# A change to a kernel

A Trainium2 kernel in raw Bass for eight cores. Each change is traced through the code before it is run; then its result is given, and at the end why.

## The inputs

From the reference program:

~~~python
D_MODEL = 1024
BATCH = 1
SEQ = 1024
DEPTH = 1
SSM_EXPAND = 2
SSM_D_INNER = SSM_EXPAND * D_MODEL
SSM_HEAD_DIM = 64
SSM_HEADS = SSM_D_INNER // SSM_HEAD_DIM
SSM_GROUPS = 8
SSM_STATE = 128
SSM_CONV = 4
SSM_CHUNK = 256
SSM_XBC = SSM_D_INNER + 2 * SSM_GROUPS * SSM_STATE
SC_WIDTH = D_MODEL
SC_CONV = 3
D_IN_PROJ = SSM_D_INNER + SSM_XBC + SSM_HEADS + 4 * SC_WIDTH
SPLIT_Z = SSM_D_INNER
SPLIT_XBC = SPLIT_Z + SSM_XBC
SPLIT_DT = SPLIT_XBC + SSM_HEADS
SPLIT_SCB = SPLIT_DT + SC_WIDTH
SPLIT_SCC = SPLIT_SCB + SC_WIDTH
SPLIT_SCX = SPLIT_SCC + SC_WIDTH
N_BRANCH = 2
DN_ALPHA = (2 * DEPTH) ** 0.25
DN_BETA = (8 * DEPTH) ** -0.25
LN_EPS = 1e-5
RMS_EPS = 1e-5
DT_MIN = 1e-3
DT_MAX = 1e-1
kernel_name = "hybrid_ssd_shortconv_gated_merge"
_drawn_inputs = setup_inputs
def setup_inputs(seed: int = 0) -> dict:
    key = jax.random.key(seed)
    ks = jax.random.split(key, 20)
    f32 = jnp.float32
    nrm = lambda k, shape, sc: jax.random.normal(k, shape, f32) * sc
    u_dt = jax.random.uniform(ks[7], (DEPTH, SSM_HEADS), f32)
    dt0 = jnp.exp(u_dt * (math.log(DT_MAX) - math.log(DT_MIN)) + math.log(DT_MIN))
    dt_bias = dt0 + jnp.log(-jnp.expm1(-dt0))
    return {
        "x": nrm(ks[0], (BATCH, SEQ, D_MODEL), 1.0),
        "c": nrm(ks[1], (BATCH, D_MODEL), 1.0),
        "w_mod": nrm(ks[2], (DEPTH, D_MODEL, 3 * D_MODEL), 0.5 * D_MODEL ** -0.5),
        "b_mod": nrm(ks[3], (DEPTH, 3 * D_MODEL), 0.01),
        "w_in": nrm(ks[4], (DEPTH, D_MODEL, D_IN_PROJ), D_MODEL ** -0.5),
        "conv_ssm_w": nrm(ks[5], (DEPTH, SSM_CONV, SSM_XBC), SSM_CONV ** -0.5),
        "conv_ssm_b": nrm(ks[6], (DEPTH, SSM_XBC), 0.01),
        "dt_bias": dt_bias,
        "a_log": jnp.log(jax.random.uniform(ks[8], (DEPTH, SSM_HEADS), f32, 1.0, 16.0)),
        "d_skip": 1.0 + nrm(ks[9], (DEPTH, SSM_HEADS), 0.1),
        "ssm_norm_w": 1.0 + nrm(ks[10], (DEPTH, SSM_D_INNER), 0.1),
        "conv_sc_w": nrm(ks[11], (DEPTH, SC_CONV, SC_WIDTH), SC_CONV ** -0.5),
        "w_branch_a": nrm(ks[12], (DEPTH, SSM_D_INNER, D_MODEL), DN_BETA * SSM_D_INNER ** -0.5),
        "w_branch_b": nrm(ks[13], (DEPTH, SC_WIDTH, D_MODEL), DN_BETA * SC_WIDTH ** -0.5),
        "w_gate": nrm(ks[14], (DEPTH, D_MODEL, N_BRANCH * D_MODEL), D_MODEL ** -0.5),
        "b_gate": nrm(ks[15], (DEPTH, N_BRANCH * D_MODEL), 0.01),
        "w_out": nrm(ks[16], (DEPTH, D_MODEL, D_MODEL), DN_BETA * D_MODEL ** -0.5),
        "ln_g": 1.0 + nrm(ks[17], (DEPTH, D_MODEL), 0.1),
        "ln_b": nrm(ks[18], (DEPTH, D_MODEL), 0.01),
    }
def setup_inputs(seed=0):
    import zlib
    import numpy as np
    out = dict(_drawn_inputs(seed))
    spreads = {}
    factors = {'b_mod': 8.0,
     'conv_ssm_b': 8.0,
     'd_skip': 8.0,
     'ssm_norm_w': 6.386,
     'b_gate': 30.065,
     'ln_b': 5.848}
    for name, (base, spread) in spreads.items():
        noise = np.random.default_rng([zlib.crc32(name.encode()), seed]).standard_normal(out[name].shape)
        drawn = base * np.exp(spread * noise) if base else spread * noise
        out[name] = __import__('jax').numpy.asarray(drawn.astype(out[name].dtype))
    for name, factor in factors.items():
        out[name] = (out[name] * factor).astype(out[name].dtype)
    return out
~~~

## The kernel

This version passes the check below. Parts that the changes do not touch are left out, as marked.

~~~python
import numpy as np
import concourse.bass as bass
from concourse import mybir
F32 = mybir.dt.float32
F32R = mybir.dt.float32r
ALU = mybir.AluOpType
ACT = mybir.ActivationFunctionType
N_CORES = 8
P = 128
SEQ = 1024
D = 1024
KT = D // P
CH = SEQ // P
OWN = SEQ - P
HALF = 512
INNER = 2 * D
GROUPS = 8
GW = INNER // GROUPS
HEADS = 32
HPG = HEADS // GROUPS
HD = INNER // HEADS
HALO = 4
WIN = P + HALO
LN_EPS = 1e-5
RMS_EPS = 1e-5
ALPHA = 2.0 ** 0.25
X_COL = INNER
B_COL = X_COL + INNER
C_COL = B_COL + GROUPS * P
DT_COL = C_COL + GROUPS * P
SCB_COL = DT_COL + HEADS
SCC_COL = SCB_COL + D
SCX_COL = SCC_COL + D
SCG_COL = SCX_COL + D
CONV_W = 0
CONV_B = CONV_W + 4 * 32
SC_W = CONV_B + 32
B_MOD = SC_W + 3 * 8
NORM_W = B_MOD + 16
C_VEC = NORM_W + 16
MASK = C_VEC + 8
N_PAR = MASK + CH
R_DTB, R_ALOG, R_DSKIP, R_GATE = 0, HEADS, 2 * HEADS, 3 * HEADS
R_MOD = R_GATE + 2 * D
R_LNG = R_MOD + D
R_LNB = R_LNG + D
N_ROWS = R_LNB + D
RAW, RING = 3, 5
TAIL_RAW = 4
AHEAD = RING - 1
CV = 2
QUARTERS = 4
QT = KT // QUARTERS
X_BY_SCALAR = 6
MOD_RING = 2
WIN_RING = 3
LO_PARTS = 2
LO_COLS = HALF // LO_PARTS
# ... lines 59 to 86 left out
WINDOWS = ("C", "SCC", "SCX")
N_UNITS = {"first": 2, "P": 1, "Z": 4, "SG": 4, "SB": 4, "GT": 4,
           "WB": 2, "WA": 1, "WO": 2}
WHOLE = ("WB", "WO")
N_TFILLS = {"dt": 2, "dtT": 1, "decay": 1, "T": 2, "A": 1, "state": 1, "y": 1, "yT": 1, "qT": 1, "mT": 1, "gate": 2}
N_OFILLS = {"C": 1, "SCC": 1, "SCX": 1, "Z": 1, "SG": 1, "SB": 1, "GT": 1, "WB": 1, "WA": 1, "WO": 1}
def numbered():
    unit, tfill, ofill = {}, {}, {}
    n = t = o = 0
    for job in schedule():
        unit[job], tfill[job], ofill[job] = n, t, o
        n += N_UNITS.get(job[0], 0)
        t += N_TFILLS.get(job[0], 0)
        if job[0] in ("WB", "WO") and job[1] % 2:
            ofill[job] = ofill[(job[0], job[1] - 1)]
        else:
            o += N_OFILLS.get(job[0], 0)
    return unit, tfill, ofill, n
def tile_kind(i):
    return divmod(i, 3)
def conv_tile(i):
    g, r = tile_kind(i)
    return 16 + g if r == 0 else 2 * g + r - 1
def build(nc, x, par_in, rows_in, w_mod, w_mod_gate, w_dt, w_units, w_windows, out):
# ... lines 111 to 114 left out
    def lo_by_vector(n):
        return n in vector_units
    def slot_before(n):
        return max(m for m in range(n % RING, n, RING) if m not in whole_units)
    def split_count(n):
        return sum(m not in whole_units for m in range(n + 1))
    def lo_value(n):
        return sum(lo_by_vector(m) == lo_by_vector(n) and m not in whole_units for m in range(n + 1))
    top = [1152]
    def place(name, shape, dt=F32, at=None):
        size = (4 * int(np.prod(shape[1:])) + 31) // 32 * 32
        where = top[0] if at is None else at
        if at is None:
            top[0] += size
        return nc.alloc_sbuf_tensor_at(name, shape, dt, offset=where)
    u2 = place("u2", [P, 2, KT, SEQ], F32R)
    u_at = top[0] - 64 * 1024
    w_sc = place("w_sc", [P, 2, QUARTERS, KT // 2, HALF], at=u_at)
    raw = place("raw", [P, RAW, 1024])
    w_hi = place("w_hi", [P, RING, 1024], F32R)
    w_lo = place("w_lo", [P, RING, 1024], F32R)
    w_win = place("w_win", [P, WIN_RING, 1024])
    u_win = place("u_win", [P, KT, WIN])
    cv_at = top[0]
    cv = place("cv", [P, CV, SEQ])
    bt_at = top[0]
    bt = place("bt", [P, CH, P])
    xw_at = top[0]
    xw = place("xw", [P, CH, GW])
    xt_at = top[0]
    xt = place("xt", [P, CH, D])
# ... lines 146 to 149 left out
    acc_g = place("acc_g", [P, D], at=xt_at + 24576)
    v_sc = place("v_sc", [P, KT, P], at=xt_at + 28672)
    h_f = place("h_f", [P, KT, P])
    acc_m = place("acc_m", [P, QUARTERS, HALF], at=cv_at + 4096)
    mod_at = top[0]
    wm = place("wm", [P, MOD_RING, D])
    bg_row = place("bg_row", [P, HALF])
# ... lines 157 to 166 left out
    wdt_raw = place("wdt_raw", [P, KT, HEADS], at=xw_at)
    wdt = place("wdt", [P, KT, 2 * HEADS], F32R, at=xw_at + 1024)
    dt_raw = place("dt_raw", [2 * HEADS, SEQ], at=xw_at + 3072)
    uf = place("uf", [P, 2, HALF], at=cv_at)
    st = place("st", [P, GW])
    dx = place("dx", [P, GW])
    cbm = place("cbm", [P, P])
# ... lines 174 to 177 left out
    ident = place("ident", [P, P])
# ... lines 179 to 181 left out
    ones = place("ones", [P, P])
    par = place("par", [P, N_PAR])
# ... lines 184 to 193 left out
    shift = place("shift", [P, KT])
    scale1 = place("scale1", [P, KT])
    stats = place("stats", [P, 2, 2, 6])
    mv = place("mv", [P, CH, 2])
    rstd = place("rstd", [P, CH])
    shift_x = place("shift_x", [P, CH], at=xw_at + 7424)
# ... lines 200 to 211 left out
    lng_b = place("lng_b", [P, D], at=u_at + 20480)
    lnb_b = place("lnb_b", [P, D], at=u_at + 28672)
    pair = [nc.alloc_psum_tensor(f"pair{k}", [P, SEQ], F32) for k in range(2)]
    tb = [nc.alloc_psum_tensor(f"tb{k}", [P, HALF], F32) for k in range(2)]
    ow = [nc.alloc_psum_tensor(f"ow{k}", [P, HALF], F32) for k in range(2)]
    x_order = [0, 2, 4, 6, 1, 3, 5, *range(7, 2 * KT)]
    u_order = [0, 2, 1, 3, *range(4, 2 * KT)]
    x_ring = [f for f in x_order if f >= 4]
    u_by_vector = (2 * KT - 2, 2 * KT - 1)
    def x_bank(f):
        return (pair[f // 2][:, HALF * (f % 2):HALF * (f % 2 + 1)] if f < 4 else
                (tb[0][:], tb[1][:], ow[0][:])[x_ring.index(f) % 3])
    S = nc.alloc_semaphore
    consts = S("consts")
    par_in_s, heads_in, wdt_in = S("par_in"), S("heads_in"), S("wdt_in")
# ... lines 227 to 230 left out
    uwin_s, uwin_ready = S("u_window_copied"), S("u_window_masked")
# ... lines 232 to 234 left out
    t_filled, t_free = S("t_filled"), [S("t_free0"), S("t_free1")]
    o_free = [S("o_free0"), S("o_free1")]
    ln_s, var_s, root_s, rstd_s = S("ln_steps"), S("variance_and_eps"), S("inverse_root"), S("rstd_ready")
    xn_act, xn_vec = S("x_normed_act"), S("x_normed_vec")
    sc_in = [S(f"w_sc_in{k}") for k in range(2 * QUARTERS)]
    mod_s, mod_sum, mod_ready, gate_s = S("mod_steps"), S("mod_summed"), S("mod_ready"), S("gate_steps")
    x_filled, uf_s, uhi_s, ulo_s, um_s = S("x_filled"), S("u_written"), S("u_hi"), S("u_lo"), S("u_masked")
    ulo_vec, um_vec = S("u_lo_by_vector"), S("u_masked_by_vector")
    tap_s, conv_s, silu_s = S("first_tap"), S("taps_added"), S("tile_ready")
# ... lines 244 to 254 left out
    GT_ORDER = [i for kind, i in jobs if kind == "GT"]
# ... lines 256 to 258 left out
    def raw_slot(n):
        m = n - tail
        if m < 0:
            return n % RAW
        turn = m % (RAW + TAIL_RAW)
        return RAW + turn if turn < TAIL_RAW else (tail - RAW + turn - TAIL_RAW) % RAW
    def raw_loads(n):
        return sum(raw_slot(m) == raw_slot(n) for m in range(n + 1))
    def raw_unit(n):
        slot = raw_slot(n)
        if slot < RAW:
            return raw[:, slot, :].rearrange("p (j c) -> p j c", j=2)
        return raw_tail[:, 2 * (slot - RAW):2 * (slot - RAW) + 2, 0:HALF]
    def hi_unit(n):
        return w_hi[:, n % RING, :].rearrange("p (j c) -> p j c", j=2)
    def lo_unit(n):
        return w_lo[:, n % RING, :].rearrange("p (j c) -> p j c", j=2)
    def last_unit(job):
        return unit[job] + N_UNITS[job[0]] - 1
    def wait_used(eng, job):
        eng.wait_ge(used, last_unit(job) + 1)
    def wait_window(eng, job):
        eng.wait_ge(win_used, win_count(job) + 1)
    def wait_t(eng, t):
        eng.wait_ge(t_filled, t + 1)
    def wait_t_read(eng, t):
        eng.wait_ge(t_free[t % 2], t // 2 + 1)
    def wait_o_read(eng, o):
        eng.wait_ge(o_free[o % 2], o // 2 + 1)
    def wait_lo(eng, n):
        eng.wait_ge(lo_vec if lo_by_vector(n) else lo_pool, lo_value(n))
    def u_lo_value(f):
        upto = u_order[:u_order.index(f) + 1]
        return sum((m in u_by_vector) == (f in u_by_vector) for m in upto)
    def wait_u_lo(eng, f):
        eng.wait_ge(ulo_vec if f in u_by_vector else ulo_s, u_lo_value(f))
    def wait_u(eng, f):
        eng.wait_ge(um_vec if f in u_by_vector else um_s, u_lo_value(f))
    def u_lo(tensor_tensor, eng, p, done, masked):
        f = u_order[p]
        kt, t = divmod(f, 2)
        hs = slice(HALF * t, HALF * (t + 1))
        tensor_tensor(u2[:, 1, kt, hs], uf[:, p % 2, :], u2[:, 0, kt, hs], ALU.subtract).then_inc(done, 1)
        eng.wait_ge(done, u_lo_value(f))
        ends = u2[:, :, kt, hs].rearrange("p a (c n) -> p a c n", c=4)[:, :, :, P - HALO:P]
        mask = par[:, MASK + 4 * t:MASK + 4 * t + 4].unsqueeze(2).unsqueeze(1).broadcast_to([P, 2, 4, HALO])
        tensor_tensor(ends, ends, mask, ALU.mult).then_inc(masked, 1)
    def bg_of(k):
        return bg_last if k == len(GT_ORDER) - 1 else bg_row
    def heads_of(row, g, n=HPG, h0=0):
        return row[:, HPG * g + h0:HPG * g + h0 + n]
    with nc.Block() as block:
        @block.sync
        def _(sp):
            def load_gate_mod(m):
                if m >= MOD_RING:
                    sp.wait_ge(gate_s, m - MOD_RING + 1)
                if m < KT:
                    sp.dma_start(wm[:, m % MOD_RING, :], w_mod_gate[m]).then_inc(mod_in[m % MOD_RING], 16)
                else:
                    sp.dma_start(wm[0:1, m % MOD_RING, :], rows_in[0:1, R_MOD:R_MOD + D]).then_inc(mod_in[m % MOD_RING], 16)
            def load_unit(n):
                if tail <= n < tail + TAIL_RAW:
                    wait_used(sp, ("P", 3 * GROUPS - 1))
                elif n >= RAW:
                    before = n - (RAW + TAIL_RAW if n >= tail else RAW)
                    if before in whole_units:
                        sp.wait_ge(used, before + 1)
                    else:
                        wait_lo(sp, before)
                sp.dma_start(raw_unit(n), w_units[n].rearrange("p (j c) -> p j c", j=2)).then_inc(raw_in[raw_slot(n)], 16)
            def load_x(first, end):
                for c in range(first, end):
                    sp.dma_start(xt[:, c, :], x[P * c:P * (c + 1), :]).then_inc(x_in[c], 16)
            def load_quarter(qd):
                for h in range(2):
                    sp.dma_start(w_sc[:, h, qd, :, :], w_mod[qd, h]).then_inc(sc_in[2 * qd + h], 16)
            sp.dma_start(par[:], par_in).then_inc(par_in_s, 16)
            load_x(0, CH // 2)
            load_quarter(0)
            load_unit(0)
            load_x(4, 5)
            load_unit(1)
            load_x(5, CH)
            for qd in range(1, QUARTERS):
                load_quarter(qd)
            sp.dma_start(wdt_raw[:], w_dt).then_inc(wdt_in, 16)
            sp.dma_start(heads_row[:], rows_in[0:1, 0:R_GATE].partition_broadcast(P).rearrange("p a d -> p (a d)")
                         ).then_inc(heads_in, 16)
            def load_window(job):
                k = win_count(job)
                if k >= WIN_RING:
                    sp.wait_ge(win_used, k - WIN_RING + 1)
                sp.dma_start(w_win[:, k % WIN_RING, :], w_windows[k]).then_inc(win_in[k % WIN_RING], 16)
            gt_loaded = [0]
            def load_gate_bias():
                k = gt_loaded[0]
                gt_loaded[0] += 1
                if k == len(GT_ORDER) - 1:
                    sp.wait_ge(gate_s, KT + 1)
                elif k:
                    wait_o_read(sp, ofill[("GT", GT_ORDER[k - 1])])
                sp.dma_start(bg_of(k)[:],
                             rows_in[0:1, R_GATE + HALF * GT_ORDER[k]:R_GATE + HALF * (GT_ORDER[k] + 1)]
                             .partition_broadcast(P).rearrange("p a d -> p (a d)")).then_inc(bg_in, 16)
# ... lines 364 to 392 left out
        def _(act):
            a_ = nc.scalar
            split = [0]
            def split_hi(upto):
                while split[0] <= min(upto, n_units - 1):
                    n = split[0]
                    split[0] += 1
                    if n in whole_units:
                        continue
                    act.wait_ge(raw_in[raw_slot(n)], 16 * raw_loads(n))
                    if n >= RING:
                        act.wait_ge(used, slot_before(n) + 1)
                    a_.copy(hi_unit(n), raw_unit(n)).then_inc(hi_done, 1)
            def normalise(c):
                act.wait_ge(rstd_s, c // (CH // 2) + 1)
                a_.activation(xt[:, c, :], xt[:, c, :], ACT.Identity, bias=shift_x[:, c:c + 1],
                              scale=rstd[:, c:c + 1]).then_inc(xn_act, 1)
            def u_fill(p):
                f = u_order[p]
                kt, t = divmod(f, 2)
                act.wait_ge(x_filled, x_order.index(f) + 1)
                act.wait_ge(mod_ready, 2 * (kt // QT + 1))
                if p >= 2:
                    wait_u_lo(act, u_order[p - 2])
                    if u_order[p - 2] % 2:
                        act.wait_ge(uwin_s, sum(m % 2 for m in u_order[:p - 1]))
                a_.activation(uf[:, p % 2, :], x_bank(f), ACT.Identity, bias=shift[:, kt:kt + 1],
                              scale=scale1[:, kt:kt + 1]).then_inc(uf_s, 1)
                act.wait_ge(uf_s, p + 1)
                a_.copy(u2[:, 0, kt, HALF * t:HALF * (t + 1)], uf[:, p % 2, :]).then_inc(uhi_s, 1)
                if t:
                    a_.copy(u_win[:, kt, :], uf[:, p % 2, HALF - WIN:HALF]).then_inc(uwin_s, 1)
            for c in range(CH // 2):
                normalise(c)
            split_hi(1)
            for p in range(2):
                u_fill(p)
            for c in range(CH // 2, X_BY_SCALAR):
                normalise(c)
            unit_after = {8: 2, 10: 3, 15: 4}
            for p in range(2, 2 * KT):
                u_fill(p)
                if p in unit_after:
                    split_hi(unit_after[p])
                if p == 13:
                    act.wait_ge(wdt_in, 16)
                    a_.copy(wdt[:, :, 0:HEADS], wdt_raw[:]).then_inc(wdt_hi_s, 1)
            for job in jobs:
                kind, i = job
# ... lines 442 to 446 left out
                elif kind == "dt":
                    act.wait_ge(heads_in, 16)
                    a_.activation(exp_a[:], heads_row[:, R_ALOG:R_ALOG + HEADS], ACT.Exp).then_inc(exp_a_s, 1)
                    for k in range(2):
                        wait_t(act, t + k)
# ... lines 452 to 531 left out
        def _(pool):
# ... lines 533 to 544 left out
            def split_lo(n):
                pool.wait_ge(hi_done, split_count(n))
                for j in range(2):
                    for h in range(LO_PARTS):
                        cs = slice(LO_COLS * h, LO_COLS * (h + 1))
                        last = g_.tensor_tensor(lo_unit(n)[:, j, cs], raw_unit(n)[:, j, cs], hi_unit(n)[:, j, cs],
                                                ALU.subtract)
                last.then_inc(lo_pool, 1)
            roots = [0]
            def inverse_root(out, var, scale, eps, root, done):
                roots[0] += 1
                g_.tensor_scalar(ms[:, 0:root], var, scale, eps, ALU.mult, ALU.add).then_inc(var_s, 1)
                pool.wait_ge(var_s, roots[0])
                g_.tensor_tensor(out, ms[:, 0:root], mhalf[:, 0:root], ALU.pow).then_inc(done, 1)
            def x_rstd(half):
                cs = slice(CH // 2 * half, CH // 2 * (half + 1))
                pool.wait_ge(ln_s, 3 * CH // 2 * (half + 1))
                inverse_root(rstd[:, cs], mv[:, cs, 1], 1.0, LN_EPS, CH // 2, root_s)
            def y_root(g):
                pool.wait_ge(sq_s, g + 1)
                inverse_root(y_rstd[:, g:g + 1], sq[:, g:g + 1], 1.0 / GW, RMS_EPS, 1, y_rstd_s)
            pool.wait_ge(par_in_s, 16)
            x_rstd(0)
            for n in range(2):
                split_lo(n)
            x_rstd(1)
            for p, f in enumerate(u_order):
                if f not in u_by_vector:
                    pool.wait_ge(uhi_s, p + 1)
                    u_lo(g_.tensor_tensor, pool, p, ulo_s, um_s)
                if f == 13:
                    pool.wait_ge(wdt_hi_s, 1)
                    g_.tensor_tensor(wdt[:, :, HEADS:2 * HEADS], wdt_raw[:], wdt[:, :, 0:HEADS], ALU.subtract
                                     ).then_inc(wdt_lo_s, 1)
# ... lines 579 to 582 left out
            for n in range(2, n_units):
# ... lines 584 to 587 left out
                if n in am_at:
                    g = am_at[n]
                    pool.wait_ge(dts, 13)
                    wait_t(pool, tfill[("decay", 0)])
                    if g:
                        wait_t(pool, tfill[("A", g - 1)])
                    for am, a_own in ((am_hi, a_hi), (am_lo, a_lo)):
                        g_.tensor_tensor(am[:], tri[:].unsqueeze(1).broadcast_to([P, HPG, P]),
# ... lines 596 to 600 left out
        def _(dve):
            v = nc.vector
            dve.wait_ge(par_in_s, 16)
            def x_rstd(half):
                cs = slice(CH // 2 * half, CH // 2 * (half + 1))
                dve.wait_ge(root_s, half + 1)
                v.scalar_tensor_tensor(out=shift_x[:, cs], in0=mv[:, cs, 0], scalar=-1.0, in1=rstd[:, cs],
                                       op0=ALU.mult, op1=ALU.mult).then_inc(rstd_s, 1)
            def x_stats(c):
                dve.wait_ge(x_in[c], 16)
                if c >= 2:
                    dve.wait_ge(ln_s, 3 * (c - 1))
                for k in range(2):
                    v.bn_stats(stats[:, c % 2, k, :], xt[:, c, HALF * k:HALF * (k + 1)]).then_inc(ln_s, 1)
                dve.wait_ge(ln_s, 3 * c + 2)
                v.bn_aggr(mv[:, c, :], stats[:, c % 2, :, :].rearrange("p a b -> p (a b)")).then_inc(ln_s, 1)
            def add_mod(qd, k):
                h, j = divmod(k, KT // 2)
                acc, rows, c_k = acc_m[:, qd, :], w_sc[:, h, qd, j, :], par[:, C_VEC + k:C_VEC + k + 1]
                if j == 0:
                    dve.wait_ge(sc_in[2 * qd + h], 16)
                if k == 0:
                    v.tensor_scalar(acc, rows, c_k, None, ALU.mult).then_inc(mod_s, 1)
                else:
                    dve.wait_ge(mod_s, KT * qd + k)
                    v.scalar_tensor_tensor(out=acc, in0=rows, scalar=c_k, in1=acc, op0=ALU.mult, op1=ALU.add
                                           ).then_inc(mod_s, 1)
            def add_gate_mod(m):
                dve.wait_ge(mod_in[m % MOD_RING], 16 * (m // MOD_RING + 1))
                rows = wm[:, m % MOD_RING, :]
                if m:
                    dve.wait_ge(gate_s, m)
                if m == 0:
                    v.tensor_scalar(acc_g[:], rows, par[:, C_VEC:C_VEC + 1], None, ALU.mult).then_inc(gate_s, 1)
                elif m < KT:
                    v.scalar_tensor_tensor(out=acc_g[:], in0=rows, scalar=par[:, C_VEC + m:C_VEC + m + 1], in1=acc_g[:],
                                           op0=ALU.mult, op1=ALU.add).then_inc(gate_s, 1)
                else:
                    v.tensor_tensor(acc_g[0:1, :], acc_g[0:1, :], rows[0:1, :], ALU.add).then_inc(gate_s, 1)
            def split_lo(n):
                dve.wait_ge(hi_done, split_count(n))
                v.tensor_tensor(lo_unit(n), raw_unit(n), hi_unit(n), ALU.subtract).then_inc(lo_vec, 1)
            def mod_columns(qd):
                kts, c0 = slice(QT * qd, QT * (qd + 1)), 2 * QT * qd
                dve.wait_ge(mod_sum, qd + 1)
                v.tensor_tensor(shift[:, kts], ow[1][:, c0:c0 + QT], par[:, B_MOD + c0:B_MOD + c0 + QT], ALU.add
                                ).then_inc(mod_ready, 1)
                v.scalar_tensor_tensor(out=scale1[:, kts], in0=ow[1][:, c0 + QT:c0 + 2 * QT], scalar=1.0,
                                       in1=par[:, B_MOD + c0 + QT:B_MOD + c0 + 2 * QT], op0=ALU.add, op1=ALU.add
                                       ).then_inc(mod_ready, 1)
            for c in range(CH // 2):
                x_stats(c)
            x_rstd(0)
            for k in range(KT):
                add_mod(0, k)
            x_stats(CH // 2)
            mod_columns(0)
            for c in range(CH // 2 + 1, CH):
                x_stats(c)
            x_rstd(1)
            dve.wait_ge(rstd_s, 2)
            for c in range(X_BY_SCALAR, CH):
                v.tensor_scalar(xt[:, c, :], xt[:, c, :], rstd[:, c:c + 1], shift_x[:, c:c + 1], ALU.mult, ALU.add
                                ).then_inc(xn_vec, 1)
            for qd in range(1, QUARTERS):
                for k in range(KT):
                    add_mod(qd, k)
                    if qd > 1 and k == 1:
                        mod_columns(qd - 1)
            mod_columns(QUARTERS - 1)
            for f in u_by_vector:
                p = u_order.index(f)
                dve.wait_ge(uhi_s, p + 1)
                u_lo(v.tensor_tensor, dve, p, ulo_vec, um_vec)
            dve.wait_ge(uwin_s, KT)
            v.tensor_scalar(u_win[:, :, 0:HALO], u_win[:, :, 0:HALO], par[:, MASK + CH - 2:MASK + CH - 1], None, ALU.mult
                            ).then_inc(uwin_ready, 1)
            def dt_steps(t):
                step = [0]
                def done(ins):
                    step[0] += 1
                    ins.then_inc(dts, 1)
# ... lines 683 to 685 left out
                dve.wait_ge(heads_in, 16)
                v.tensor_tensor(dtv[0][:], parts[:, :, 0, :], bias, ALU.add).then_inc(dt_sum_s, 1)
                dve.wait_ge(dt_sum_s, 1)
                v.tensor_tensor(dtv[0][:], parts[:, :, 1, :], dtv[0][:], ALU.add).then_inc(t_free[t % 2], 1)
                wait_t_read(dve, t)
                done(v.scalar_tensor_tensor(out=dtv[1][:], in0=dtv[0][:], scalar=-1.0, in1=dtv[0][:],
# ... lines 692 to 911 left out
        def _(pe):
            mm = nc.tensor.matmul
            tr = nc.tensor.transpose
            def three(bank, s_hi, s_lo, m_hi, m_lo, start, stop):
                mm(bank, s_hi, m_hi, start=start, stop=False)
                mm(bank, s_hi, m_lo, start=False, stop=False)
                return mm(bank, s_lo, m_hi, start=False, stop=stop)
            def tile_part(n, i, h, ks):
                s, hs = n % RING, slice(HALF * h, HALF * (h + 1))
                for k in ks:
                    f = slice(P * k, P * (k + 1))
                    last = three(pair[i % 2][:, hs], w_hi[:, s, f], w_lo[:, s, f], u2[:, 0, k, hs], u2[:, 1, k, hs],
                                 k == 0, k == KT - 1)
                return last
            def unit_block(bank, n, j, hi, lo):
                wait_lo(pe, n)
                for k in (2 * j, 2 * j + 1):
                    s, cs = n % RING, slice(HALF * (k % 2), HALF * (k % 2 + 1))
                    last = three(bank[:], hi[:, k, :], lo[:, k, :], w_hi[:, s, cs], w_lo[:, s, cs], k == 0, k == KT - 1)
                last.then_inc(used, 1)
            def whole_block(bank, n, j, rows):
                pe.wait_ge(raw_in[raw_slot(n)], 16 * raw_loads(n))
                for k in (2 * j, 2 * j + 1):
                    last = mm(bank[:], rows[:, k, :], raw_unit(n)[:, k % 2, :], start=k == 0, stop=k == KT - 1)
                last.then_inc(used, 1)
            def t_bank(t):
                if t >= 2:
                    wait_t_read(pe, t - 2)
                return tb[t % 2]
            def o_bank(o):
                if o >= 2:
                    wait_o_read(pe, o - 2)
                return ow[o % 2]
            def x_transposes(f):
                kt, t = divmod(f, 2)
                pe.wait_ge(xn_act, X_BY_SCALAR if t else CH // 2)
                if t:
                    pe.wait_ge(xn_vec, CH - X_BY_SCALAR)
                if f >= 4 and x_ring.index(f) >= 3:
                    pe.wait_ge(uf_s, u_order.index(x_ring[x_ring.index(f) - 3]) + 1)
                for j in range(4):
                    last = tr(x_bank(f)[:, P * j:P * (j + 1)], xt[:, 4 * t + j, P * kt:P * (kt + 1)], ident[:])
                last.then_inc(x_filled, 1)
            def mod_sums(qd):
                pe.wait_ge(mod_s, KT * (qd + 1))
                if qd:
                    pe.wait_ge(mod_ready, 2 * qd)
                for j in range(2 * QT):
                    last = mm(ow[1][:, 2 * QT * qd + j:2 * QT * qd + j + 1], acc_m[:, qd, P * j:P * (j + 1)], ones[:, 0:1],
                              start=True, stop=True)
                last.then_inc(mod_sum, 1)
            def first_tile(n, f):
                k, h = divmod(f, 2)
                wait_lo(pe, n)
                wait_u(pe, f)
                if k == 0:
                    pe.wait_ge(uf_s, u_order.index(2 * n + h) + 1)
                last = tile_part(n, n, h, (k,))
                if f == 2 * KT - 1:
                    last.then_inc(used, 1)
            pe.wait_ge(consts, 5)
            x_transposes(0)
            mod_sums(0)
            for f in (2, 4, 6):
                x_transposes(f)
            first_tile(0, 0)
            first_tile(1, 0)
            first_tile(0, 2)
            for f in (1, 3):
                x_transposes(f)
            first_tile(1, 2)
            x_transposes(5)
            first_tile(0, 1)
            first_tile(1, 1)
            mod_sums(1)
            first_tile(0, 3)
            first_tile(1, 3)
            for qd in range(1, QUARTERS):
                x_transposes(2 * QT * qd + 3)
                for j in range(2 * QT):
                    f = 2 * QT * qd + j
                    for n in range(2):
                        first_tile(n, f)
                    if qd < QUARTERS - 1:
                        if j == 1:
                            mod_sums(qd + 1)
                        if j < 3:
                            x_transposes(f + 4)
            for job in jobs:
                kind, i = job
                n, t, o = unit[job], tfill[job], ofill[job]
# ... lines 1003 to 1014 left out
                elif kind == "Q":
                    tile_part(unit[("P", i)], i, 1, range(KT)).then_inc(used, 1)
                elif kind == "dtT":
                    bank = t_bank(t)
# ... lines 1019 to 1118 left out
def lay_out_units(w_in, w_gate, w_a, w_b, w_out):
    def stationary(w):
        return [w.reshape(KT, P, P).transpose(1, 0, 2).reshape(P, KT * P)]
    def moving(w):
        return [w[2 * P * j:2 * P * (j + 1)].reshape(2, P, HALF).transpose(1, 0, 2).reshape(P, 2 * HALF)
                for j in range(w.shape[0] // (2 * P))]
    def prefix(i):
        g, r = tile_kind(i)
        c0 = B_COL + P * g if r == 0 else X_COL + GW * g + P * (r - 1)
        return stationary(w_in[:, c0:c0 + P])
    units, windows = [], []
    for kind, i in schedule():
        if kind == "first":
            units += prefix(0) + prefix(1)
        elif kind == "P":
            units += prefix(i)
        elif kind in WINDOWS:
            c0 = {"C": C_COL, "SCC": SCC_COL, "SCX": SCX_COL}[kind] + P * i
            windows += stationary(w_in[:, c0:c0 + P])
        elif kind in ("Z", "SG", "SB"):
            c0 = {"Z": 0, "SG": SCG_COL, "SB": SCB_COL}[kind] + HALF * i
            units += moving(w_in[:, c0:c0 + HALF])
        elif kind == "GT":
            units += moving(w_gate[:, HALF * i:HALF * (i + 1)])
        elif kind == "WB":
            units += moving(w_b[:, HALF * (i // 2):HALF * (i // 2 + 1)])[2 * (i % 2):2 * (i % 2) + 2]
        elif kind == "WA":
            g, b = divmod(i, 2)
            units += moving(w_a[GW * g:GW * (g + 1), HALF * b:HALF * (b + 1)])
        elif kind == "WO":
            units += moving(w_out[:, HALF * (i // 2):HALF * (i // 2 + 1)])[2 * (i % 2):2 * (i % 2) + 2]
    return np.stack(units), np.stack(windows)
def kernel(**inputs):
# ... lines 1152 to 1157 left out
    sc_w = a["conv_sc_w"][0].reshape(3, 8, P).transpose(2, 1, 0).reshape(P, 3 * 8)
    b_mod, w_mod = a["b_mod"][0], a["w_mod"][0]
    b_shift, b_scale = columns(b_mod[0:D]), columns(b_mod[D:2 * D])
    quarter = lambda row, qd: slice(row + QT * P * qd, row + QT * P * (qd + 1))
    w_sc = np.stack([np.concatenate([w_mod[:, quarter(0, qd)], w_mod[:, quarter(D, qd)]], 1)
                     .reshape(2, KT // 2, P, HALF).transpose(0, 2, 1, 3) for qd in range(QUARTERS)])
    b_sc = [b[:, QT * qd:QT * (qd + 1)] for qd in range(QUARTERS) for b in (b_shift, b_scale)]
    rows = np.concatenate([a["dt_bias"][0], a["a_log"][0], a["d_skip"][0], a["b_gate"][0], b_mod[2 * D:],
                           a["ln_g"][0], a["ln_b"][0]])[None]
    w_in = a["w_in"][0]
    w_dt = w_in[:, DT_COL:DT_COL + HEADS].reshape(KT, P, HEADS).transpose(1, 0, 2)
    units, windows = lay_out_units(w_in, a["w_gate"][0], a["w_branch_a"][0], a["w_branch_b"][0], a["w_out"][0])
# ... lines 1170 to 1172 left out
    for core in range(N_CORES):
# ... lines 1174 to 1176 left out
        par = np.concatenate([conv_w, columns(a["conv_ssm_b"][0]), sc_w, *b_sc,
                              columns(a["ssm_norm_w"][0]), columns(a["c"][0]), mask], 1)
# ... lines 1179 to 1181 left out
    given = {name: nc.dram_tensor(name, value.shape, F32, kind="ExternalInput").ap() for name, value in in_maps[0].items()}
    out = nc.dram_tensor("out", (P, D), F32, kind="ExternalOutput").ap()
# ... lines 1184 to 1188 left out
~~~

## The check

Each version is built for the chip and then run in the instruction-level simulator with its race detector on. The run must end, and the outputs must be finite and agree with the reference within bounds. A version can fail by a data race, a semaphore race, a deadlock, NaN or inf, wrong values, a read of memory that it has not written, or a refusal by the build. The simulator fills memory that was never written with NaN and refuses most reads of bytes that still belong to an earlier tile. The race detector takes semaphore waits and drains, with what follows from them, as order. Queue order serves between TensorE's matmuls and transposes, except in the row-tile case below; on another engine it does not order a compute instruction's write after an earlier compute instruction's read, whatever the distance. It also counts as data races, when nothing orders them, two engines on one PSUM bank and 32-partition quadrant, reads included; two matmuls from different row tiles of one tiling mode into one bank and quadrant; and two Pool instructions in which different Q7 cores both read or both write the same 16 partitions, the cores being counted from each operand's start partition. A wait on an engine's compute instruction covers its earlier compute instructions. Most reads of SBUF or PSUM bytes last written under another tensor's name are refused, padding included.

## Change 1, to the kernel above

~~~diff
--- before.py
+++ after.py
@@ -44,13 +44,12 @@
 R_MOD = R_GATE + 2 * D
 R_LNG = R_MOD + D
 R_LNB = R_LNG + D
-N_ROWS = R_LNB + D
+R_C = R_LNB + D
+N_ROWS = R_C + D
 RAW, RING = 3, 5
 TAIL_RAW = 4
 AHEAD = RING - 1
 CV = 2
-QUARTERS = 4
-QT = KT // QUARTERS
 X_BY_SCALAR = 6
 MOD_RING = 2
 WIN_RING = 3
@@ -129,7 +128,7 @@
         return nc.alloc_sbuf_tensor_at(name, shape, dt, offset=where)
     u2 = place("u2", [P, 2, KT, SEQ], F32R)
     u_at = top[0] - 64 * 1024
-    w_sc = place("w_sc", [P, 2, QUARTERS, KT // 2, HALF], at=u_at)
+    w_sc = place("w_sc", [P, 2, KT, D], at=u_at)
     raw = place("raw", [P, RAW, 1024])
     w_hi = place("w_hi", [P, RING, 1024], F32R)
     w_lo = place("w_lo", [P, RING, 1024], F32R)
@@ -150,7 +149,8 @@
     acc_g = place("acc_g", [P, D], at=xt_at + 24576)
     v_sc = place("v_sc", [P, KT, P], at=xt_at + 28672)
     h_f = place("h_f", [P, KT, P])
-    acc_m = place("acc_m", [P, QUARTERS, HALF], at=cv_at + 4096)
+    c_row = place("c_row", [1, D], at=xw_at)
+    b_scale1 = place("b_scale1", [P, KT], at=xw_at + 4096)
     mod_at = top[0]
     wm = place("wm", [P, MOD_RING, D])
     bg_row = place("bg_row", [P, HALF])
@@ -167,7 +167,7 @@
     wdt_raw = place("wdt_raw", [P, KT, HEADS], at=xw_at)
     wdt = place("wdt", [P, KT, 2 * HEADS], F32R, at=xw_at + 1024)
     dt_raw = place("dt_raw", [2 * HEADS, SEQ], at=xw_at + 3072)
-    uf = place("uf", [P, 2, HALF], at=cv_at)
+    uf = place("uf", [P, 2, SEQ], at=cv_at)
     st = place("st", [P, GW])
     dx = place("dx", [P, GW])
     cbm = place("cbm", [P, P])
@@ -212,15 +212,10 @@
     lng_b = place("lng_b", [P, D], at=u_at + 20480)
     lnb_b = place("lnb_b", [P, D], at=u_at + 28672)
     pair = [nc.alloc_psum_tensor(f"pair{k}", [P, SEQ], F32) for k in range(2)]
-    tb = [nc.alloc_psum_tensor(f"tb{k}", [P, HALF], F32) for k in range(2)]
-    ow = [nc.alloc_psum_tensor(f"ow{k}", [P, HALF], F32) for k in range(2)]
-    x_order = [0, 2, 4, 6, 1, 3, 5, *range(7, 2 * KT)]
-    u_order = [0, 2, 1, 3, *range(4, 2 * KT)]
-    x_ring = [f for f in x_order if f >= 4]
-    u_by_vector = (2 * KT - 2, 2 * KT - 1)
-    def x_bank(f):
-        return (pair[f // 2][:, HALF * (f % 2):HALF * (f % 2 + 1)] if f < 4 else
-                (tb[0][:], tb[1][:], ow[0][:])[x_ring.index(f) % 3])
+    tbs = nc.alloc_psum_tensor("tbs", [P, SEQ], F32)
+    tb = [tbs[:, HALF * k:HALF * (k + 1)] for k in range(2)]
+    ows = nc.alloc_psum_tensor("ows", [P, SEQ], F32)
+    ow = [ows[:, HALF * k:HALF * (k + 1)] for k in range(2)]
     S = nc.alloc_semaphore
     consts = S("consts")
     par_in_s, heads_in, wdt_in = S("par_in"), S("heads_in"), S("wdt_in")
@@ -235,9 +230,9 @@
     t_filled, t_free = S("t_filled"), [S("t_free0"), S("t_free1")]
     o_free = [S("o_free0"), S("o_free1")]
     ln_s, var_s, root_s, rstd_s = S("ln_steps"), S("variance_and_eps"), S("inverse_root"), S("rstd_ready")
-    xn_act, xn_vec = S("x_normed_act"), S("x_normed_vec")
-    sc_in = [S(f"w_sc_in{k}") for k in range(2 * QUARTERS)]
-    mod_s, mod_sum, mod_ready, gate_s = S("mod_steps"), S("mod_summed"), S("mod_ready"), S("gate_steps")
+    xn_act, xn_vec, xn_pool = S("x_normed_act"), S("x_normed_vec"), S("x_normed_pool")
+    sc_in, c_in, c_bank_s = [S(f"w_sc_in{k}") for k in range(KT)], S("c_row_in"), S("c_broadcast")
+    mod_ready, gate_s, b1_s = S("mod_ready"), S("gate_steps"), S("scale_bias_plus_one")
     x_filled, uf_s, uhi_s, ulo_s, um_s = S("x_filled"), S("u_written"), S("u_hi"), S("u_lo"), S("u_masked")
     ulo_vec, um_vec = S("u_lo_by_vector"), S("u_masked_by_vector")
     tap_s, conv_s, silu_s = S("first_tap"), S("taps_added"), S("tile_ready")
@@ -287,19 +282,15 @@
         eng.wait_ge(o_free[o % 2], o // 2 + 1)
     def wait_lo(eng, n):
         eng.wait_ge(lo_vec if lo_by_vector(n) else lo_pool, lo_value(n))
-    def u_lo_value(f):
-        upto = u_order[:u_order.index(f) + 1]
-        return sum((m in u_by_vector) == (f in u_by_vector) for m in upto)
-    def wait_u_lo(eng, f):
-        eng.wait_ge(ulo_vec if f in u_by_vector else ulo_s, u_lo_value(f))
-    def wait_u(eng, f):
-        eng.wait_ge(um_vec if f in u_by_vector else um_s, u_lo_value(f))
-    def u_lo(tensor_tensor, eng, p, done, masked):
-        f = u_order[p]
-        kt, t = divmod(f, 2)
+    def u_lo(tensor_tensor, eng, kt, t, done, masked):
         hs = slice(HALF * t, HALF * (t + 1))
-        tensor_tensor(u2[:, 1, kt, hs], uf[:, p % 2, :], u2[:, 0, kt, hs], ALU.subtract).then_inc(done, 1)
-        eng.wait_ge(done, u_lo_value(f))
+        eng.wait_ge(uhi_s, kt + 1)
+        parts = LO_PARTS if t == 0 else 1
+        for part in range(parts):
+            cs = slice(HALF * t + HALF // parts * part, HALF * t + HALF // parts * (part + 1))
+            last = tensor_tensor(u2[:, 1, kt, cs], uf[:, kt % 2, cs], u2[:, 0, kt, cs], ALU.subtract)
+        last.then_inc(done, 1)
+        eng.wait_ge(done, kt + 1)
         ends = u2[:, :, kt, hs].rearrange("p a (c n) -> p a c n", c=4)[:, :, :, P - HALO:P]
         mask = par[:, MASK + 4 * t:MASK + 4 * t + 4].unsqueeze(2).unsqueeze(1).broadcast_to([P, 2, 4, HALO])
         tensor_tensor(ends, ends, mask, ALU.mult).then_inc(masked, 1)
@@ -330,18 +321,17 @@
             def load_x(first, end):
                 for c in range(first, end):
                     sp.dma_start(xt[:, c, :], x[P * c:P * (c + 1), :]).then_inc(x_in[c], 16)
-            def load_quarter(qd):
-                for h in range(2):
-                    sp.dma_start(w_sc[:, h, qd, :, :], w_mod[qd, h]).then_inc(sc_in[2 * qd + h], 16)
+            def load_mod(kt):
+                for a in range(2):
+                    sp.dma_start(w_sc[:, a, kt, :], w_mod[kt, a]).then_inc(sc_in[kt], 16)
             sp.dma_start(par[:], par_in).then_inc(par_in_s, 16)
-            load_x(0, CH // 2)
-            load_quarter(0)
+            sp.dma_start(c_row[:], rows_in[0:1, R_C:R_C + D]).then_inc(c_in, 16)
+            load_x(0, CH)
             load_unit(0)
-            load_x(4, 5)
+            load_mod(0)
             load_unit(1)
-            load_x(5, CH)
-            for qd in range(1, QUARTERS):
-                load_quarter(qd)
+            for kt in range(1, KT):
+                load_mod(kt)
             sp.dma_start(wdt_raw[:], w_dt).then_inc(wdt_in, 16)
             sp.dma_start(heads_row[:], rows_in[0:1, 0:R_GATE].partition_broadcast(P).rearrange("p a d -> p (a d)")
                          ).then_inc(heads_in, 16)
@@ -407,34 +397,29 @@
                 act.wait_ge(rstd_s, c // (CH // 2) + 1)
                 a_.activation(xt[:, c, :], xt[:, c, :], ACT.Identity, bias=shift_x[:, c:c + 1],
                               scale=rstd[:, c:c + 1]).then_inc(xn_act, 1)
-            def u_fill(p):
-                f = u_order[p]
-                kt, t = divmod(f, 2)
-                act.wait_ge(x_filled, x_order.index(f) + 1)
-                act.wait_ge(mod_ready, 2 * (kt // QT + 1))
-                if p >= 2:
-                    wait_u_lo(act, u_order[p - 2])
-                    if u_order[p - 2] % 2:
-                        act.wait_ge(uwin_s, sum(m % 2 for m in u_order[:p - 1]))
-                a_.activation(uf[:, p % 2, :], x_bank(f), ACT.Identity, bias=shift[:, kt:kt + 1],
+            def u_fill(kt):
+                act.wait_ge(x_filled, kt + 1)
+                act.wait_ge(mod_ready, 2 * kt + 2)
+                if kt >= 2:
+                    act.wait_ge(ulo_s, kt - 1)
+                    act.wait_ge(ulo_vec, kt - 1)
+                    act.wait_ge(uwin_s, kt - 1)
+                a_.activation(uf[:, kt % 2, :], tbs[:], ACT.Identity, bias=shift[:, kt:kt + 1],
                               scale=scale1[:, kt:kt + 1]).then_inc(uf_s, 1)
-                act.wait_ge(uf_s, p + 1)
-                a_.copy(u2[:, 0, kt, HALF * t:HALF * (t + 1)], uf[:, p % 2, :]).then_inc(uhi_s, 1)
-                if t:
-                    a_.copy(u_win[:, kt, :], uf[:, p % 2, HALF - WIN:HALF]).then_inc(uwin_s, 1)
+                act.wait_ge(uf_s, kt + 1)
+                a_.copy(u2[:, 0, kt, :], uf[:, kt % 2, :]).then_inc(uhi_s, 1)
+                a_.copy(u_win[:, kt, :], uf[:, kt % 2, SEQ - WIN:SEQ]).then_inc(uwin_s, 1)
             for c in range(CH // 2):
                 normalise(c)
-            split_hi(1)
-            for p in range(2):
-                u_fill(p)
+            split_hi(0)
             for c in range(CH // 2, X_BY_SCALAR):
                 normalise(c)
-            unit_after = {8: 2, 10: 3, 15: 4}
-            for p in range(2, 2 * KT):
-                u_fill(p)
-                if p in unit_after:
-                    split_hi(unit_after[p])
-                if p == 13:
+            for kt in range(KT):
+                u_fill(kt)
+                if kt == 0:
+                    split_hi(1)
+                if kt == KT - 1:
+                    split_hi(2)
                     act.wait_ge(wdt_in, 16)
                     a_.copy(wdt[:, :, 0:HEADS], wdt_raw[:]).then_inc(wdt_hi_s, 1)
             for job in jobs:
@@ -565,14 +550,16 @@
                 inverse_root(y_rstd[:, g:g + 1], sq[:, g:g + 1], 1.0 / GW, RMS_EPS, 1, y_rstd_s)
             pool.wait_ge(par_in_s, 16)
             x_rstd(0)
-            for n in range(2):
-                split_lo(n)
             x_rstd(1)
-            for p, f in enumerate(u_order):
-                if f not in u_by_vector:
-                    pool.wait_ge(uhi_s, p + 1)
-                    u_lo(g_.tensor_tensor, pool, p, ulo_s, um_s)
-                if f == 13:
+            pool.wait_ge(rstd_s, 2)
+            g_.tensor_scalar(xt[:, CH - 1, :], xt[:, CH - 1, :], rstd[:, CH - 1:CH], shift_x[:, CH - 1:CH], ALU.mult, ALU.add
+                             ).then_inc(xn_pool, 1)
+            split_lo(0)
+            for kt in range(KT):
+                u_lo(g_.tensor_tensor, pool, kt, 0, ulo_s, um_s)
+                if kt == 0:
+                    split_lo(1)
+                if kt == KT - 1:
                     pool.wait_ge(wdt_hi_s, 1)
                     g_.tensor_tensor(wdt[:, :, HEADS:2 * HEADS], wdt_raw[:], wdt[:, :, 0:HEADS], ALU.subtract
                                      ).then_inc(wdt_lo_s, 1)
@@ -614,17 +601,14 @@
                     v.bn_stats(stats[:, c % 2, k, :], xt[:, c, HALF * k:HALF * (k + 1)]).then_inc(ln_s, 1)
                 dve.wait_ge(ln_s, 3 * c + 2)
                 v.bn_aggr(mv[:, c, :], stats[:, c % 2, :, :].rearrange("p a b -> p (a b)")).then_inc(ln_s, 1)
-            def add_mod(qd, k):
-                h, j = divmod(k, KT // 2)
-                acc, rows, c_k = acc_m[:, qd, :], w_sc[:, h, qd, j, :], par[:, C_VEC + k:C_VEC + k + 1]
-                if j == 0:
-                    dve.wait_ge(sc_in[2 * qd + h], 16)
-                if k == 0:
-                    v.tensor_scalar(acc, rows, c_k, None, ALU.mult).then_inc(mod_s, 1)
-                else:
-                    dve.wait_ge(mod_s, KT * qd + k)
-                    v.scalar_tensor_tensor(out=acc, in0=rows, scalar=c_k, in1=acc, op0=ALU.mult, op1=ALU.add
-                                           ).then_inc(mod_s, 1)
+            def add_mod(kt):
+                dve.wait_ge(sc_in[kt], 32)
+                if kt == 0:
+                    dve.wait_ge(c_bank_s, 1)
+                    dve.wait_ge(b1_s, 1)
+                for a, start, total in ((0, par[:, B_MOD + kt:B_MOD + kt + 1], shift), (1, b_scale1[:, kt:kt + 1], scale1)):
+                    v.tensor_tensor_reduce(out=w_sc[:, a, kt, :], in0=w_sc[:, a, kt, :], in1=ows[:], scale=1.0, scalar=start,
+                                           op0=ALU.mult, op1=ALU.add, accum_out=total[:, kt:kt + 1]).then_inc(mod_ready, 1)
             def add_gate_mod(m):
                 dve.wait_ge(mod_in[m % MOD_RING], 16 * (m // MOD_RING + 1))
                 rows = wm[:, m % MOD_RING, :]
@@ -640,38 +624,22 @@
             def split_lo(n):
                 dve.wait_ge(hi_done, split_count(n))
                 v.tensor_tensor(lo_unit(n), raw_unit(n), hi_unit(n), ALU.subtract).then_inc(lo_vec, 1)
-            def mod_columns(qd):
-                kts, c0 = slice(QT * qd, QT * (qd + 1)), 2 * QT * qd
-                dve.wait_ge(mod_sum, qd + 1)
-                v.tensor_tensor(shift[:, kts], ow[1][:, c0:c0 + QT], par[:, B_MOD + c0:B_MOD + c0 + QT], ALU.add
-                                ).then_inc(mod_ready, 1)
-                v.scalar_tensor_tensor(out=scale1[:, kts], in0=ow[1][:, c0 + QT:c0 + 2 * QT], scalar=1.0,
-                                       in1=par[:, B_MOD + c0 + QT:B_MOD + c0 + 2 * QT], op0=ALU.add, op1=ALU.add
-                                       ).then_inc(mod_ready, 1)
-            for c in range(CH // 2):
+            v.tensor_scalar(b_scale1[:], par[:, B_MOD + KT:B_MOD + 2 * KT], 1.0, None, ALU.add).then_inc(b1_s, 1)
+            for c in range(CH // 2 + 1):
                 x_stats(c)
             x_rstd(0)
-            for k in range(KT):
-                add_mod(0, k)
-            x_stats(CH // 2)
-            mod_columns(0)
             for c in range(CH // 2 + 1, CH):
                 x_stats(c)
             x_rstd(1)
             dve.wait_ge(rstd_s, 2)
-            for c in range(X_BY_SCALAR, CH):
+            for c in range(X_BY_SCALAR, CH - 1):
                 v.tensor_scalar(xt[:, c, :], xt[:, c, :], rstd[:, c:c + 1], shift_x[:, c:c + 1], ALU.mult, ALU.add
                                 ).then_inc(xn_vec, 1)
-            for qd in range(1, QUARTERS):
-                for k in range(KT):
-                    add_mod(qd, k)
-                    if qd > 1 and k == 1:
-                        mod_columns(qd - 1)
-            mod_columns(QUARTERS - 1)
-            for f in u_by_vector:
-                p = u_order.index(f)
-                dve.wait_ge(uhi_s, p + 1)
-                u_lo(v.tensor_tensor, dve, p, ulo_vec, um_vec)
+            for kt in range(KT):
+                add_mod(kt)
+                for m in {0: [0], 1: []}.get(kt, [kt - 1]):
+                    u_lo(v.tensor_tensor, dve, m, 1, ulo_vec, um_vec)
+            u_lo(v.tensor_tensor, dve, KT - 1, 1, ulo_vec, um_vec)
             dve.wait_ge(uwin_s, KT)
             v.tensor_scalar(u_win[:, :, 0:HALO], u_win[:, :, 0:HALO], par[:, MASK + CH - 2:MASK + CH - 1], None, ALU.mult
                             ).then_inc(uwin_ready, 1)
@@ -942,61 +910,35 @@
                 if o >= 2:
                     wait_o_read(pe, o - 2)
                 return ow[o % 2]
-            def x_transposes(f):
-                kt, t = divmod(f, 2)
-                pe.wait_ge(xn_act, X_BY_SCALAR if t else CH // 2)
-                if t:
-                    pe.wait_ge(xn_vec, CH - X_BY_SCALAR)
-                if f >= 4 and x_ring.index(f) >= 3:
-                    pe.wait_ge(uf_s, u_order.index(x_ring[x_ring.index(f) - 3]) + 1)
-                for j in range(4):
-                    last = tr(x_bank(f)[:, P * j:P * (j + 1)], xt[:, 4 * t + j, P * kt:P * (kt + 1)], ident[:])
+            def x_transposes(kt):
+                if kt:
+                    pe.wait_ge(uf_s, kt)
+                for c in range(CH):
+                    if kt == 0 and c % 4 == 0:
+                        pe.wait_ge(xn_act, X_BY_SCALAR if c else CH // 2)
+                    if kt == 0 and c == X_BY_SCALAR:
+                        pe.wait_ge(xn_vec, CH - 1 - X_BY_SCALAR)
+                        pe.wait_ge(xn_pool, 1)
+                    last = tr(tbs[:, P * c:P * (c + 1)], xt[:, c, P * kt:P * (kt + 1)], ident[:])
                 last.then_inc(x_filled, 1)
-            def mod_sums(qd):
-                pe.wait_ge(mod_s, KT * (qd + 1))
-                if qd:
-                    pe.wait_ge(mod_ready, 2 * qd)
-                for j in range(2 * QT):
-                    last = mm(ow[1][:, 2 * QT * qd + j:2 * QT * qd + j + 1], acc_m[:, qd, P * j:P * (j + 1)], ones[:, 0:1],
-                              start=True, stop=True)
-                last.then_inc(mod_sum, 1)
-            def first_tile(n, f):
-                k, h = divmod(f, 2)
+            def first_tile(n, k):
                 wait_lo(pe, n)
-                wait_u(pe, f)
-                if k == 0:
-                    pe.wait_ge(uf_s, u_order.index(2 * n + h) + 1)
-                last = tile_part(n, n, h, (k,))
-                if f == 2 * KT - 1:
+                for h in range(2):
+                    pe.wait_ge(um_vec if h else um_s, k + 1)
+                    last = tile_part(n, n, h, (k,))
+                if k == KT - 1:
                     last.then_inc(used, 1)
             pe.wait_ge(consts, 5)
+            pe.wait_ge(c_in, 16)
+            for h in range(2):
+                last = mm(ow[h], ones[0:1, :], c_row[0:1, HALF * h:HALF * (h + 1)], start=True, stop=True)
+            last.then_inc(c_bank_s, 1)
             x_transposes(0)
-            mod_sums(0)
-            for f in (2, 4, 6):
-                x_transposes(f)
-            first_tile(0, 0)
-            first_tile(1, 0)
-            first_tile(0, 2)
-            for f in (1, 3):
-                x_transposes(f)
-            first_tile(1, 2)
-            x_transposes(5)
-            first_tile(0, 1)
-            first_tile(1, 1)
-            mod_sums(1)
-            first_tile(0, 3)
-            first_tile(1, 3)
-            for qd in range(1, QUARTERS):
-                x_transposes(2 * QT * qd + 3)
-                for j in range(2 * QT):
-                    f = 2 * QT * qd + j
-                    for n in range(2):
-                        first_tile(n, f)
-                    if qd < QUARTERS - 1:
-                        if j == 1:
-                            mod_sums(qd + 1)
-                        if j < 3:
-                            x_transposes(f + 4)
+            for k in range(KT):
+                if k < KT - 1:
+                    x_transposes(k + 1)
+                for n in range(2):
+                    first_tile(n, k)
             for job in jobs:
                 kind, i = job
                 n, t, o = unit[job], tfill[job], ofill[job]
@@ -1158,12 +1100,10 @@
     sc_w = a["conv_sc_w"][0].reshape(3, 8, P).transpose(2, 1, 0).reshape(P, 3 * 8)
     b_mod, w_mod = a["b_mod"][0], a["w_mod"][0]
     b_shift, b_scale = columns(b_mod[0:D]), columns(b_mod[D:2 * D])
-    quarter = lambda row, qd: slice(row + QT * P * qd, row + QT * P * (qd + 1))
-    w_sc = np.stack([np.concatenate([w_mod[:, quarter(0, qd)], w_mod[:, quarter(D, qd)]], 1)
-                     .reshape(2, KT // 2, P, HALF).transpose(0, 2, 1, 3) for qd in range(QUARTERS)])
-    b_sc = [b[:, QT * qd:QT * (qd + 1)] for qd in range(QUARTERS) for b in (b_shift, b_scale)]
+    w_sc = w_mod[:, 0:2 * D].reshape(D, 2, KT, P).transpose(2, 1, 3, 0)
+    b_sc = [b_shift, b_scale]
     rows = np.concatenate([a["dt_bias"][0], a["a_log"][0], a["d_skip"][0], a["b_gate"][0], b_mod[2 * D:],
-                           a["ln_g"][0], a["ln_b"][0]])[None]
+                           a["ln_g"][0], a["ln_b"][0], a["c"][0]])[None]
     w_in = a["w_in"][0]
     w_dt = w_in[:, DT_COL:DT_COL + HEADS].reshape(KT, P, HEADS).transpose(1, 0, 2)
     units, windows = lay_out_units(w_in, a["w_gate"][0], a["w_branch_a"][0], a["w_branch_b"][0], a["w_out"][0])
~~~

### Trace

1. The hunks, in order.
- Constants: `R_C` extends the rows; `QUARTERS` and `QT` go.
- `w_sc` becomes `[P, 2, KT, D]` at `u_at`.
- `acc_m` goes; `c_row` `[1, D]` is placed at `xw_at` and `b_scale1` `[P, KT]` at `xw_at + 4096`.
- `uf` doubles to `[P, 2, SEQ]` at `cv_at`.
- PSUM: `tbs` and `ows`, two banks each, replace four one-bank tensors; `tb` and `ow` become slices.
- Semaphores: `xn_pool`, `c_in`, `c_bank_s` and `b1_s` are new, `sc_in` has eight members, `mod_s` and `mod_sum` go.
- `u_lo` works per `kt` and half.
- SP: loads `c_row`, then all x, then `load_mod(kt)` in place of the quarters.
- ACT: `u_fill(kt)` covers 1024 columns; the splits move.
- Pool: normalises chunk 7 and takes half 0 of every `u_lo`.
- DVE: `add_mod` is two `tensor_tensor_reduce` per `kt`; half 1 of every `u_lo`.
- PE: broadcasts `c_row` into `ows`, transposes into `tbs`, runs `first_tile(n, k)`.
- Host: new layout for `w_sc`, `b_sc` and `rows`.

2. Shapes of the weights. `w_mod[:, 0:2 * D].reshape(D, 2, KT, P).transpose(2, 1, 3, 0)` gives (8, 2, 128, 1024). `w_mod[kt, a]` is 128 by 1024 and matches `w_sc[:, a, kt, :]`. Partition p holds the weights of output column `128*kt + p`, so a free-axis product with c gives the right column sum. `b_sc` puts shift in columns 0 to 7 and scale in 8 to 15; `b_scale1` reads `B_MOD + KT` onward and adds 1. The values agree.

3. `w_sc` over `u2`. Both take 64 KiB from the start of `u2`. `w_sc[:, a, kt]` lies at 32768*a + 4096*kt, exactly under `u2[:, a, kt]`. Could ACT overwrite weights still in use? `act.wait_ge(mod_ready, 2 * kt + 2)` requires both reductions of that `kt`, and their in-place outputs, to be complete. Trips: kt = 0 needs 2, kt = 3 needs 8, kt = 7 needs 16. Pool and DVE write the low half after `eng.wait_ge(uhi_s, kt + 1)`, which follows. Closed.

4. Legality of `add_mod`. `in0` is SBUF and `in1=ows[:]` is PSUM, so only one tensor input is in PSUM, as the Trainium skill's PSUM page requires of VectorE. The output is SBUF fp32. `ows` spans two banks, written by two matmuls of 512 columns each, one bank per matmul. The K=1 matmul uses `ones[0:1, :]` and `c_row[0:1, ...]`, both from partition 0.

5. Who orders `ows`? PE increments `c_bank_s` after the second matmul; DVE waits for 1 before kt = 0. The next PE writes to `ow` come in the jobs, after `first_tile(., 7)` waits `um_s` and `um_vec` at 8. Those follow `uhi_s` 8, hence `mod_ready` 16, hence every read of `ows`. Closed.

6. `tbs`. Transposes for kt wait `uf_s` at kt, the completion of the ACT read of kt-1. ACT waits `x_filled` kt+1. For kt = 0 PE waits `xn_act` 4 (3 + 1, that is `CH // 2`), then 6, then `xn_vec` 1 and `xn_pool` 1. The chunk counts are ACT 6, DVE 1 and Pool 1, in total 8. No bank overlap between engines.

7. `uf` slots. `u_fill(2)` writes slot 0 after `ulo_s` 1, `ulo_vec` 1 and `uwin_s` 1, which are the three readers of kt = 0; the `uhi_s` copy is covered by either low-half wait. `u_fill(7)` waits for 6 on each, which covers kt = 5. The 8192 bytes equal `cv`'s size. Closed for the printed accesses.

8. Does the loop lock up? Pool's `x_rstd(1)` needs `ln_s` 24, and DVE's `x_rstd(0)` needs `root_s` 1, which Pool supplies before that. Pool waits `rstd_s` 2, normalises chunk 7, then `split_lo(0)` takes `hi_done` 1 from ACT's `split_hi(0)`. DVE: `add_mod(0)`, `u_lo` 0, `add_mod(1)` and `u_lo` 0's successor only at kt = 2. `u_fill(1)` needs `mod_ready` 4 and no `ulo`; `u_fill(2)` needs `ulo_vec` 1 and `mod_ready` 6; then DVE takes `u_lo` 1. ACT splits unit 1 after `u_fill(0)` and Pool's `split_lo(1)` follows `u_lo(0)`. At kt = 7 DVE does `u_lo` 6, then 7. No cycle shows.

9. The kt semantics of `u_lo`. Pool writes half 0 in two parts and waits `ulo_s` kt+1 before masking; DVE writes half 1 in one and waits `ulo_vec` kt+1. PE waits `um_s` or `um_vec` at k+1. Separate counters, each with one incrementer. Closed.

10. New overlays at `xw_at`. `c_row` covers bytes 0 to 4095 of partition 0. `wdt_raw` is `[P, KT, HEADS]` at the same `xw_at`: 8*32*4 = 1024 bytes, bytes 0 to 1023 on all partitions, partition 0 included. `wdt` covers 1024 to 3071, `dt_raw` 3072 to 7167, `b_scale1` 4096 to 4127. `shift_x` at 7424 is clear.

11. `wdt` and `c_row`: ACT writes `wdt` after `u_fill(7)`, thus after `mod_ready` 16 and so after `c_bank_s` 1. Ordered behind PE's read. `b_scale1` is read by DVE before the same count, so a `dt_raw` write that follows the first tiles would be behind it too; that writer is in omitted lines.

12. `wdt_raw` and `c_row`: what orders the DMA `sp.dma_start(wdt_raw[:], w_dt)` after PE's read `mm(ow[h], ones[0:1, :], c_row[0:1, ...])`? Walking the SP queue up to it: par; `c_row` with `c_in`; `load_x(0, CH)`, no wait; `load_unit(0)`, where n is below `RAW` and, as the first prefix unit, not in the tail range; `load_mod(0)`, no wait; `load_unit(1)`, likewise; `load_mod(1)` to `load_mod(7)`, no wait; then `wdt_raw`. SP has waited on nothing. PE's read is signalled by `c_bank_s`, on which only DVE waits.

13. Could something else order it? The wdt DMA increments `wdt_in`, which only constrains later readers. The PE read waits `c_in` and `consts`, neither of which concerns `wdt_raw`. The 8 MiB of weights issued in between makes the overwrite late in time, but that is distance and not order. The write of `wdt_raw` also overlaps the write of `c_row` by an earlier DMA of the same queue; the Trainium skill's DMA page states that two DMAs on the same engine or queue are not ordered and that only the completion semaphore orders them. SP never waits `c_in`. So elements 0 to 255 of `c_row` have a read by PE and two DMA writes with no order. Before the change no printed tensor lay in bytes 0 to 1023 there this early, so the waitless load was harmless.

14. Forecast. Values, counts and PSUM order hold on the printed lines. The fault is the SP load of `wdt_raw` over `c_row` with no wait, present on every schedule since the waits do not exist. It should be reported as a data race; in simulated time the values would probably be right, so nothing earlier should fail.

Verdict before the run: it fails with a data race (chance of passing: 4 in 100).

### Result

The version failed with a data race.

~~~text
RaceCondition: Single-core race (core 0)
WRITE(wdt_raw_88) without proper synchronization with prior op READ(c_row_67) which is PE instruction #1, but this WRITE is only synchronized with PE instructions through #0. The current op is SDMA packets on HWDGE queue of SP (qSPDynamicHW) engines 0,1,2,3,4,5,6,7,8,9,10,11,12,13,14,15 (#28 on engine 0).
Prior Instruction I-2595 :  PE Matmult wait:S[c_row_in]>=16 out=[dt.float32@ows_set:[[1024, 128], [1, 512]]] in=[dt.float32@c_row_67_set:[[1024, 1], [1, 512]], dt.float32@ones_103_set:[[128, 1], [1, 128]]] start_tensor_calc=True stop_tensor_calc=True tile_size=(32, 128) tile_position=(0, 0) 
Current Instruction I-164 :  SP DMACopy out=[dt.float32@wdt_raw_88_set:[[256, 128], [1, 256]]] in=[dt.float32@w_dt_set:[[256, 128], [1, 256]]] queue=qSPDynamicHW mode=Copy oob_is_err=True cce_op=AluOpType.bypass single_packet=False ant_dge_precooked=True  update:S[wdt_in]+=16
~~~

## Trying a fix

Steps 12 and 13 found this fault: WRITE(wdt_raw_88) is the SP load `I-164`, READ(c_row_67) is the broadcast matmul `I-2595`, PE instruction #1, and the write is ordered only through #0. SP needs a wait on `c_bank_s`, whose increment covers both matmuls and, through `c_in`, the earlier load.

~~~diff
--- before.py
+++ after.py
@@ -333,4 +333,5 @@
             for kt in range(1, KT):
                 load_mod(kt)
+            sp.wait_ge(c_bank_s, 1)
             sp.dma_start(wdt_raw[:], w_dt).then_inc(wdt_in, 16)
             sp.dma_start(heads_row[:], rows_in[0:1, 0:R_GATE].partition_broadcast(P).rearrange("p a d -> p (a d)")
~~~

Count 1 on `c_bank_s` comes with the second matmul, so the write of `wdt_raw` is behind both reads of `c_row` and the DMA that filled it. PE gets there on `consts` and `c_in` alone; `c_row` is loaded before the wait, so no cycle appears. The new risk is a second race behind this one, likely from a left-out writer of `dt_raw` over `b_scale1`, or from left-out uses of the merged PSUM tensors. Both look ordered by the first tiles. Chance of passing: 84 in 100.

The patched version passed the check.

The run confirms that one wait on `c_bank_s` clears the reported race and that no deadlock or second fault follows in the simulator; the patched version was not run on a chip. The patch cures the fault and keeps the whole change. It gives up the freedom of the `wdt_raw` load, and of the SP loads queued after it, to start before the broadcast. Placing `c_row` clear of the 1024 bytes of `wdt_raw` is another place to mend.

## Why change 1 failed

The deciding rule is in the check: a write over bytes that another engine reads needs an order that follows from semaphore waits or drains, and the SP queue position or the amount of data loaded in between gives none. In the passing kernel the same load also had no wait, and no printed early tensor lay in those bytes.

On a chip nothing orders the pair either. A late PE would read weights as c. The 8 MiB of mod loads in between makes that unlikely (not run).

The trace in hindsight. The forecast was right, by the real cause. Steps 10 and 12 decided it: the shared bytes 0 to 1023, then the SP queue walked to `wdt_raw` without meeting a wait.

Recounted: `ln_s` 24, `mod_ready` 2, 4, 6 and 16, 8192 bytes for `uf`, elements 0 to 255 of `c_row`, 8 MiB of weights.

Step 13's "a read by PE and two DMA writes with no order" is too wide: PE waits `c_in` 16, so its read is ordered after the DMA write of `c_row`, and only the write of `wdt_raw` is unordered against the other two. Step 13's second pair, the DMA write of `c_row` against that of `wdt_raw`, is not in the message. In the patched version the same wait orders it, since PE waits `c_in` before the broadcast. Step 11 left the `dt_raw` writer to omitted lines; the patched version keeps `c_row` and `b_scale1` where the change put them and passes, so the check found that writer ordered. Steps 3 to 9 are supported by the same pass, for the check only. Step 14's right values in simulated time were a guess, not run for the failing version.

To carry over. When a new early buffer is overlaid on an address that a load already uses, walk the loading queue from its start to that load and find a wait that covers the new buffer's last use; a load that was safe without a wait before may have none.
